# A change to a kernel

A Trainium2 kernel in raw Bass. Each change is traced through the code before it is run; then its result is given, and at the end why.

## The inputs

From the reference program:

~~~python
D_MODEL = 1024
BATCH = 1
SEQ = 256
DEPTH = 1
MEM_LEN = 256
DA_HEADS = 4
DA_QK_DIM = 64
DA_V_DIM = 2 * DA_QK_DIM
DA_QK_WIDTH = DA_HEADS * 2 * DA_QK_DIM
DA_WIDTH = DA_HEADS * DA_V_DIM
Q_BLOCK = 128
HG_HEADS = 4
HG_K = 128
HG_V = 128
HG_WIDTH = HG_HEADS * HG_K
HG_CHUNK = 64
CA_HEADS = 4
CA_DIM = 128
CA_WIDTH = CA_HEADS * CA_DIM
N_BRANCH = 3
IN_WIDTHS = (DA_QK_WIDTH, DA_QK_WIDTH, DA_WIDTH,
             HG_WIDTH, HG_WIDTH, HG_HEADS * HG_V, HG_HEADS * HG_V,
             CA_WIDTH, N_BRANCH * D_MODEL)
IN_TOTAL = sum(IN_WIDTHS)
N_EXPERTS = 16
N_GROUPS = 4
EXPERTS_PER_GROUP = N_EXPERTS // N_GROUPS
TOP_K = 2
D_EXPERT = 512
EPS = 1e-6
kernel_name = "hybrid_diffattn_hgrn2_memxattn_groupmoe"
_drawn_inputs = setup_inputs
def setup_inputs(seed: int = 0) -> dict:
    key = jax.random.key(seed)
    ks = jax.random.split(key, 20)
    f32 = jnp.float32
    D = D_MODEL
    n = lambda k, shape, s: jax.random.normal(k, shape, f32) * s
    return {
        "x": n(ks[0], (BATCH, SEQ, D), 1.0),
        "mem": n(ks[1], (BATCH, MEM_LEN, D), 1.0),
        "g_mix": 1.0 + n(ks[2], (DEPTH, D), 0.02),
        "w_in": n(ks[3], (DEPTH, D, IN_TOTAL), D ** -0.5),
        "da_lambda": n(ks[4], (DEPTH, 4, DA_QK_DIM), 0.1),
        "da_sub_g": 1.0 + n(ks[5], (DEPTH, DA_V_DIM), 0.02),
        "hg_lower_bounds": n(ks[6], (DEPTH, HG_WIDTH), 0.1),
        "hg_out_g": 1.0 + n(ks[7], (DEPTH, HG_V), 0.02),
        "g_mem": 1.0 + n(ks[8], (DEPTH, D), 0.02),
        "w_mem_kv": n(ks[9], (DEPTH, D, 2 * CA_WIDTH), D ** -0.5),
        "w_branch": n(ks[10], (DEPTH, N_BRANCH, DA_WIDTH, D), DA_WIDTH ** -0.5),
        "w_out": n(ks[11], (DEPTH, D, D), 0.5 * D ** -0.5),
        "g_ffn": 1.0 + n(ks[12], (DEPTH, D), 0.02),
        "w_router": n(ks[13], (D, N_EXPERTS), D ** -0.5),
        "router_bias": n(ks[14], (N_EXPERTS,), 0.01),
        "w_exp_gate": n(ks[15], (DEPTH, N_EXPERTS, D, D_EXPERT), D ** -0.5),
        "w_exp_up": n(ks[16], (DEPTH, N_EXPERTS, D, D_EXPERT), D ** -0.5),
        "w_exp_down": n(ks[17], (DEPTH, N_EXPERTS, D_EXPERT, D), 0.5 * D_EXPERT ** -0.5),
        "g_final": 1.0 + n(ks[18], (D,), 0.02),
    }
def setup_inputs(seed=0):
    import zlib
    import numpy as np
    out = dict(_drawn_inputs(seed))
    spreads = {}
    factors = {'da_lambda': 58.724,
     'hg_out_g': 20.341,
     'g_mem': 8.0,
     'g_final': 8.447,
     'da_sub_g': 5.471,
     'g_ffn': 3.359}
    for name, (base, spread) in spreads.items():
        noise = np.random.default_rng([zlib.crc32(name.encode()), seed]).standard_normal(out[name].shape)
        drawn = base * np.exp(spread * noise) if base else spread * noise
        out[name] = __import__('jax').numpy.asarray(drawn.astype(out[name].dtype))
    for name, factor in factors.items():
        out[name] = (out[name] * factor).astype(out[name].dtype)
    return out
~~~

## The kernel

This version passes the check below. Parts that the changes do not touch are left out, as marked.

~~~python
from contextlib import ExitStack
import concourse.bass as bass
from concourse import mybir
ALU = mybir.AluOpType
ACT = mybir.ActivationFunctionType
AX_X = mybir.AxisListType.X
F32 = mybir.dt.float32
F32R = mybir.dt.float32r
I32 = mybir.dt.int32
P = 128
SEQ = 256
TT = SEQ // P
D = 1024
KT = D // P
HEADS = 4
W = 512
WT = W // P
QK = 64
HALF = W
EPS = 1e-6
LAM_INIT = 0.2
NEG = -1.0e30
N_EXPERTS = 16
PAIRS = N_EXPERTS // 2
GROUPS = 4
SLOTS = P // 2
ROUNDS = SEQ // SLOTS
SLOT = 4096
# ... lines 29 to 35 stand in the diff
            "gate_ca0": 12, "gate_ca1": 13}
UNITS = ["hg_f", "hg_q", "hg_i", "hg_g", "da_q", "da_k", "da_v", "mv", "mk", "ca_q",
         "gate_hg0", "gate_hg1", "gate_da0", "gate_da1", "gate_ca0", "w_hg", "gate_ca1",
         "w_da", "w_ca", "w_out0", "w_out1"]
NU = len(UNITS)
TURNED = {"hg_f", "hg_q", "da_q", "da_k", "mk", "ca_q"}
BRANCH = {"w_da": 0, "w_hg": 1, "w_ca": 2}
JOBS = []
for _u in UNITS:
    JOBS += [(_u, 0), (_u, 1)] if _u in BRANCH else [(_u, 0)]
NJ = len(JOBS)
PARTS = [2 if _u in BRANCH else 4 for _u, _ in JOBS]
ACT_JOBS = [n for n, (u, _) in enumerate(JOBS) if u not in BRANCH and not u.startswith("w_out")]
GATE_AT = {"gate_hg0": 0, "gate_hg1": 1, "gate_da0": 2, "gate_da1": 3, "gate_ca0": 4, "gate_ca1": 0}
LEVELS = [0, 1, 2, 4, 8, 16, 32, 64, 128]
NL = len(LEVELS)
HG_STEPS = [[0], [1, 2], [3], [4, 5], [6], [7], [8]]
# ... lines 53 to 71 stand in the diff
        work.append(("ca_t", job - 12))
    if 11 <= job < 11 + HEADS:
        work.append(("ca_s", job - 11))
    if job == 16:
        work += [("da_y", 0), ("da_y", 1)]
# ... lines 77 to 83 stand in the diff
def schedule():
    order = []
    chunks = [(n, q) for n in range(NJ) for q in range(PARTS[n])]
    done = 0
    for n in range(NJ):
        beside = side_work(n - 1) if n else []
        share = -(-len(beside) // PARTS[n])
        early = JOBS[n][0] in BRANCH or JOBS[n][0].startswith("w_out")
        for q in range(PARTS[n]):
            order.append(("part", n, q))
            if q == PARTS[n] - 1 and early:
                order.append(("read", n, 0))
            if done + 4 < len(chunks):
                order.append(("split", *chunks[done + 4]))
            done += 1
            order += [("side", *w) for w in beside[q * share:(q + 1) * share]]
        if not early:
            order.append(("read", n, 0))
    return order
def build(nc, x_in, mem_in, g_mix, w_in, da_lambda, da_sub_g, lower, out_g, g_mem, w_mem_kv,
          w_branch, w_out, g_ffn, w_router, router_bias, w_gate, w_up, w_down, g_final, out):
    with ExitStack() as ctx:
        def sem(name):
            return ctx.enter_context(nc.semaphore(name))
        bank = [ctx.enter_context(nc.psum_tensor(f"bank{i}", [P, 512], F32)) for i in range(8)]
# ... lines 109 to 116 left out
        act_hi = at_("act_hi", 72, KT, SEQ, dt=F32R)
# ... lines 118 to 122 left out
        f_t = at_("f_t", 148, HEADS, SEQ)
        qp_t = at_("qp_t", 152, HEADS, SEQ)
        o_da = at_("o_da", 156, TT, HEADS, P)
        mv = at_("mv", 160, TT, W)
        ks_t = at_("ks_t", 164, HEADS, SEQ)
        at = at_("at", 168, 2 * HEADS, P)
        cross = at_("cross", 172, HEADS, P)
# ... lines 130 to 132 left out
        tmp = at_("tmp", 180, D)
        v_hg = at_("v_hg", 184, TT, W)
        g_hg = at_("g_hg", 188, TT, W)
# ... lines 136 to 142 left out
        sub_gain = at_("sub_gain", 204.25, P)
        hg_gain = at_("hg_gain", 204.75, P)
        small = at_("small", 205.25, 160)
        wr = at_("wr", 205.875, KT, N_EXPERTS)
        bias_r = at_("bias_r", 206.375, N_EXPERTS)
        lower_t = at_("lower_t", 206.4375, HEADS)
        ints = at_("ints", 206.5, SLOTS, dt=I32)
# ... lines 150 to 152 left out
        q_da = at_("q_da", 132, HEADS, SEQ)
        k_da = at_("k_da", 136, HEADS, SEQ)
        mem_hi = at_("mem_hi", 140, KT, SEQ, dt=F32R)
        mem_lo = at_("mem_lo", 120, KT, SEQ, dt=F32R)
        mk_t = at_("mk_t", 144, HEADS, SEQ)
        q_ca = at_("q_ca", 140, HEADS, SEQ)
        merged = at_("merged", 140, TT, D)
        o_hg = at_("o_hg", 148, TT, HEADS, P)
        p_ca_t = at_("p_ca_t", 170, TT, SEQ)
        y_hi = {b: at_(f"y{b}_hi", kib, HEADS, SEQ, dt=F32R) for b, kib in ((1, 164), (0, 188), (2, 184))}
        y_lo = {b: at_(f"y{b}_lo", kib, HEADS, SEQ, dt=F32R) for b, kib in ((1, 172), (0, 192), (2, 148))}
# ... lines 164 to 174 left out
        before = p_da_t[:, 0:P]
        ones = p_da_t[:, P:2 * P]
        slot_no = p_da_t[:, 2 * P:2 * P + SLOTS]
        falling = p_da_t[:, 3 * P - N_EXPERTS:3 * P]
        route = p_da[:, :, :].rearrange("p m s -> p (m s)")
        PAD = N_EXPERTS + 2
        note = route[:, 320:580]
        def route_buf(n, cols=N_EXPERTS):
# ... lines 183 to 190 left out
        ss_h, v_h, y_h, n_h = (small[:, i:i + 8] for i in (32, 40, 48, 56))
# ... lines 192 to 215 left out
        squares_done, normed_ready = sem("squares_done"), sem("normed_ready")
# ... lines 217 to 224 left out
        hgo_done, hgo_read, hgn_ready = sem("hgo_done"), sem("hgo_read"), sem("hgn_ready")
# ... lines 226 to 229 left out
        dao_done, dao_read, dan_ready = sem("dao_done"), sem("dao_read"), sem("dan_ready")
# ... lines 231 to 237 left out
        logits_done, logits_exp, hot_ready, rank_done, routed = (
            sem(n) for n in ("logits_done", "logits_exp", "hot_ready", "rank_done", "routed"))
# ... lines 240 to 242 left out
        gate_sig, expert_act = sem("gate_sig"), sem("expert_act")
# ... lines 244 to 246 left out
        scat_done, scat_read = sem("scat_done"), sem("scat_read")
# ... lines 248 to 284 left out
        def _(sp):
# ... lines 286 to 296 left out
            smalls = gains[1:] + [
                (sub_gain[:, :], bcast(da_sub_g[0])), (hg_gain[:, :], bcast(out_g[0])),
# ... lines 299 to 302 left out
            for dst, src in smalls:
                sp.dma_start(dst, src, allow_slow_non_contiguous=dst.shape[-1] in (HEADS, KT))\
                    .then_inc(small_loaded, 16)
            for n, u in enumerate(UNITS):
# ... lines 307 to 315 left out
                elif u in ("mk", "mv"):
                    src = w_kv_v[:, 0 if u == "mk" else 1]
                elif u in BRANCH:
# ... lines 319 to 323 left out
            def load_quad(quad, first):
                for m in range(6 * QUAD):
# ... lines 326 to 328 left out
                    if isinstance(quad, int) and quad == 0 and m < 8:
                        if m == 0:
                            sp.wait_ge(job_done, jobs_with(UNITS.index("w_hg")))
                            sp.wait_ge(day_done, 2)
                            sp.wait_ge(cao_done, HEADS)
                        elif m < 6:
# ... lines 335 to 343 left out
            sp.wait_ge(routed, 1)
            many = sp.value_load(ints[0:1, 0:1])
# ... lines 346 to 354 left out
        def _(pool):
            steps = [0]
            def then(ins):
                steps[0] += 1
                ins.then_inc(pool_step, 1)
                pool.wait_ge(pool_step, steps[0])
# ... lines 361 to 384 left out
            pool.wait_ge(dao_done, HEADS)
            then(pool.iota(ints[:, 0:SLOTS], pattern=[[1, SLOTS]], base=1, channel_multiplier=0))
            then(pool.tensor_copy(slot_no, ints[:, 0:SLOTS]))
            then(pool.iota(ints[:, 0:N_EXPERTS], pattern=[[-1, N_EXPERTS]], base=N_EXPERTS, channel_multiplier=0))
            then(pool.tensor_copy(falling, ints[:, 0:N_EXPERTS]))
# ... lines 390 to 402 left out
        def _(act):
            steps = [0]
            def then(ins):
                steps[0] += 1
                ins.then_inc(act_step, 1)
                act.wait_ge(act_step, steps[0])
# ... lines 409 to 411 left out
            def squares(src, loaded=None):
                for t in range(TT):
# ... lines 414 to 416 left out
                    act.activation(tmp[:, :], src[:, t, :], ACT.Square, accum_out=ss_x[:, t:t + 1])\
# ... lines 418 to 430 left out
            def round_turned(dst, k0, b, count, gains=None):
                act.wait_ge(turned_done, count)
                if gains is None:
                    last = act.activation(dst[:, k0:k0 + 2, :],
                                          bank[b][:, :].rearrange("p (k s) -> p k s", k=2), ACT.Copy)
                else:
                    for k in range(2):
                        last = act.activation(dst[:, k0 + k, :], bank[b][:, k * SEQ:(k + 1) * SEQ], ACT.Copy,
                                              scale=gains[:, k0 + k:k0 + k + 1])
                last.then_inc(turned_read, 1)
            def norm_tile(src, dst, n):
                act.wait_ge(root_ready, n)
                act.activation(dst[:, 0, :], src[:, 0, :], ACT.Copy, scale=y_x[:, 0:1])\
                    .then_inc(normed_ready, 1)
# ... lines 445 to 449 left out
            for b in range(4):
                round_turned(act_hi, 2 * b, b, b + 1, gain_t[0])
            split_chunk(0, 2)
            split_chunk(0, 3)
            act.wait_ge(lam_ready, 1)
            act.activation(lam_w[:, 2:4], lam_w[:, 0:2], ACT.Exp).then_inc(lam_exp, 1)
            act.activation(lb_w[:, 4:8], lb_w[:, 0:4], ACT.Exp).then_inc(lam_exp, 1)
            def halves(dst):
                return [dst[:, 0:512], dst[:, 512:1024]]
            flat = lambda b: b[:, :, :].rearrange("p a s -> p (a s)")
            copies = {"hg_i": v_hg, "da_q": q_da, "da_k": k_da, "da_v": v_da, "mk": mk_t, "mv": mv, "ca_q": q_ca}
            def read_job(n):
                u, _ = JOBS[n]
                b = [bank[2 * (n % 2)], bank[2 * (n % 2) + 1]]
                act.wait_ge(job_done, n + 1)
                last = None
                if u in copies:
                    for i, d in enumerate(halves(flat(copies[u]))):
                        last = act.activation(d, b[i][:, :], ACT.Copy)
                elif u == "hg_f":
                    for i, d in enumerate(halves(flat(f_t))):
                        last = act.activation(d, b[i][:, :], ACT.Sigmoid)
                elif u in ("hg_q", "hg_g"):
                    if u == "hg_q":
                        act.wait_ge(normed_ready, 4)
                    else:
                        act.wait_ge(raw_free, 1)
                    for i, d in enumerate(halves(flat(qp_t if u == "hg_q" else g_hg))):
                        act.activation(d, b[i][:, :], ACT.Copy)
                    for i, d in enumerate(halves(tmp)):
                        last = act.activation(d, b[i][:, :], ACT.Sigmoid)
                else:
                    if u == "gate_ca1":
                        act.wait_ge(dve_read, 2)
                    for i in range(2):
                        last = act.activation(gates[:, GATE_AT[u], i, :], b[i][:, :], ACT.Sigmoid)
                last.then_inc(act_read, 1)
            for what, n, k in ORDER:
                if what == "split":
                    split_chunk(n, k)
                elif what == "read":
                    if n in ACT_JOBS:
                        read_job(n)
                    if JOBS[n][0].startswith("w_out"):
                        half = int(JOBS[n][0][-1])
                        for t in range(TT):
                            act.wait_ge(x2_ready, 2 * half + t + 1)
                            n_square[0] += 1
                            act.activation(tmp[:, 0:W], x[:, t, half * W:(half + 1) * W], ACT.Square,
                                           accum_out=ss_half[:, 2 * half + t:2 * half + t + 1])\
                                .then_inc(squares_done, 1)
                            act.wait_ge(squares_done, n_square[0])
                elif what == "side":
                    kind = n
                    if kind == "mem_squares":
                        act.wait_ge(mem_loaded, 16)
                        act.wait_ge(normed_ready, 2)
                        squares(mem)
                    if kind == "mem_norm":
                        norm_tile(mem, mem_n, 2)
                    if kind == "mem_t":
                        act.wait_ge(small_loaded, 16 * 8)
# ... lines 512 to 524 stand in the diff
                    if kind == "hg_y":
                        act.wait_ge(hgy_done, k + 1)
                        act.activation(flat(y_hi[1])[:, k * 512:(k + 1) * 512], bank[4 + 2 * k][:, :],
                                       ACT.Copy).then_inc(hgy_read, 1)
                    if kind == "da_s":
                        act.wait_ge(das_max, k + 1)
                        for m in range(2):
                            for t in range(TT):
                                c = slice(0, P) if t == 0 else slice(P, 3 * P)
                                col = 2 * m + t
                                last = act.activation(p_da[:, m, c], p_da[:, m, c], ACT.Exp,
                                                      bias=mx[:, col:col + 1], scale=QK ** -0.5,
                                                      accum_out=sm[:, col:col + 1])
                        last.then_inc(das_exp, 1)
                    if kind == "da_t":
                        act.wait_ge(dat_done, k + 1)
                        act.activation(p_da_t[:, :], bank[7][:, 0:384], ACT.Copy).then_inc(dat_read, 1)
                    if kind == "da_y":
                        act.wait_ge(day_done, k + 1)
                        act.activation(flat(y_hi[0])[:, k * 512:(k + 1) * 512], bank[4 + 2 * k][:, :],
# ... lines 545 to 560 left out
            for b in range(2):
                round_turned(x2_t, 4 + 2 * b, 6 + b, 15 + b, gain_t[2])
# ... lines 563 to 565 left out
            for t in range(TT):
                act.activation(score[:, t, :], bank[t][:, 0:N_EXPERTS], ACT.Exp,
# ... lines 568 to 599 left out
            def round_(r):
                read_pick(r * (PAIRS + 1))
                with act.Fori(0, PAIRS // QUAD) as q:
                    for j in range(QUAD):
                        pair(r, q * QUAD + j)
            round_(0)
            act.wait_ge(routed, 1)
            many = act.value_load(ints[0:1, 0:1])
            with act.If(many > SLOTS):
                with act.Fori(1, ROUNDS) as r:
                    round_(r)
# ... lines 611 to 613 left out
        def _(pe):
# ... lines 615 to 623 left out
            pe.wait_ge(normed_ready, 2)
            turn(normed, range(4), 0)
            def job_part(n, q):
# ... lines 627 to 629 left out
                if q == 0:
# ... lines 631 to 639 left out
                    if u in BRANCH and half == 0:
                        pe.wait_ge(*{0: (day_rest, 2), 1: (hgy_rest, 2), 2: (cao_rest, HEADS)}[BRANCH[u]])
# ... lines 642 to 648 left out
                x_hi, x_lo, kn = act_hi, act_lo, KT
                if u in ("mv", "mk"):
                    x_hi, x_lo = mem_hi, mem_lo
                elif u in BRANCH:
# ... lines 653 to 670 left out
            def hg_p(l):
# ... lines 672 to 678 left out
                for h in range(HEADS):
# ... lines 680 to 694 left out
            def hg_o(t):
# ... lines 696 to 698 left out
                for h in range(HEADS):
# ... lines 700 to 739 left out
            def ca_s(h):
                if h == 0:
                    pe.wait_ge(das_read, HEADS)
# ... lines 743 to 760 left out
            def ca_o(h):
                pe.wait_ge(cat_read, h + 1)
                if h == 0:
                    pe.wait_ge(dao_read, HEADS)
# ... lines 765 to 770 left out
            def turn_merge(half):
                pe.wait_ge(day_rest, 2)
                pe.wait_ge(cao_rest, HEADS)
# ... lines 774 to 794 left out
            def logits(half):
                pe.wait_ge(turned_read, 14 + 2 * half)
                for t in range(TT):
                    for k in range(4 * half, 4 * half + 4):
                        last = pe.matmul(bank[t][:, 0:N_EXPERTS],
                                         x2_t[:, k, t * P:(t + 1) * P], wr[:, k, :],
                                         start=(k == 0), stop=(k == KT - 1))
                if half == 1:
                    last.then_inc(logits_done, 1)
            for what, n, k in ORDER:
                if what == "part":
                    job_part(n, k)
                elif what == "side":
                    kind = n
                    if kind == "mem_t":
                        pe.wait_ge(normed_ready, 4)
                        turn(mem_n, range(4, 8), 4)
                    elif kind == "turn_merge":
                        turn_merge(k)
                    elif kind == "x2_t":
                        turn_x2(0)
                    elif kind == "logits":
                        logits(0)
                    elif kind == "hg_p":
                        hg_p(k)
                    elif kind == "hg_o":
# ... lines 821 to 827 stand in the diff
                        turn_heads(o_hg, k, 4 + 2 * k, hgy_done)
                    elif kind == "da_s":
                        da_s(k)
                    elif kind == "da_t":
                        da_t(k)
                    elif kind == "da_o":
# ... lines 834 to 840 stand in the diff
                        turn_heads(o_da, k, 4 + 2 * k, day_done)
                    elif kind == "ca_s":
                        ca_s(k)
                    elif kind == "ca_t":
                        ca_t(k)
                    elif kind == "ca_o":
                        ca_o(k)
            turn_x2(1)
            logits(1)
            fill(FILL)
            pe.wait_ge(hot_ready, 1)
            pe.wait_ge(consts_made, 3)
            rk = [bank[1][:, 0:N_EXPERTS], bank[1][:, N_EXPERTS:2 * N_EXPERTS], bank[0][:, 0:N_EXPERTS]]
            pe.matmul(rk[0], before, hot[:, 0, :], start=True, stop=True)
            pe.matmul(rk[1], before, hot[:, 1, :], start=True, stop=False)
            pe.matmul(rk[1], ones, hot[:, 0, :], start=False, stop=True).then_inc(rank_done, 1)
            pe.matmul(rk[2], ones, hot[:, 0, :], start=True, stop=False)
            pe.matmul(rk[2], ones, hot[:, 1, :], start=False, stop=True).then_inc(rank_done, 1)
            def pick(g):
# ... lines 860 to 869 left out
            def expert_mm(b, lhs, kind, quad, j, cols=slice(0, W)):
                kn = KT if kind < 2 else WT
                ws = []
                for e in range(2):
# ... lines 874 to 876 left out
                    ws.append(slot[s][:, :].rearrange("p (k n) -> p k n", k=kn))
# ... lines 878 to 882 left out
            def pair(r, q, j):
# ... lines 884 to 888 left out
                pe.wait_ge(scat_read, i * 4 + 1)
# ... lines 890 to 893 left out
                pe.wait_ge(expert_act, i + 1)
# ... lines 895 to 899 left out
                pe.wait_ge(expert_act, i + 2)
# ... lines 901 to 913 left out
                for t in range(TT):
                    for c in range(2):
# ... lines 916 to 918 left out
                        if n >= 1:
                            pe.wait_ge(scat_read, i * 4 + n)
# ... lines 921 to 923 left out
            def round_(r):
                pick(r * (PAIRS + 1))
                with pe.Fori(0, PAIRS // QUAD) as q:
                    for j in range(QUAD):
                        pair(r, q, j)
            fill(1)
            pe.wait_ge(xn_ready, 2)
            round_(0)
            pe.wait_ge(routed, 1)
            many = pe.value_load(ints[0:1, 0:1])
            with pe.If(many > SLOTS):
                with pe.Fori(1, ROUNDS) as r:
                    round_(r)
        @block.vector
        def _(dve):
            steps = [0]
            def then(ins):
                steps[0] += 1
                ins.then_inc(dve_step, 1)
                dve.wait_ge(dve_step, steps[0])
            def flat(b):
                return b[:, :, :].rearrange("p a s -> p (a s)")
            def root(ss, v, y, n, width, ready=None):
                then(dve.tensor_scalar(v, ss, 1.0 / width, EPS, ALU.mult, ALU.add))
                then(dve.tensor_scalar(y.bitcast(I32), v.bitcast(I32), 1, None, ALU.logical_shift_right))
                then(dve.tensor_scalar(y.bitcast(I32), y.bitcast(I32), -1.0, float(0x5f3759df), ALU.mult,
                                       ALU.add))
                for i in range(3):
                    then(dve.tensor_tensor(n, y, y, ALU.mult))
                    then(dve.scalar_tensor_tensor(n, n, -0.5, v, ALU.mult, ALU.mult))
                    then(dve.scalar_tensor_tensor(y, n, 1.5, y, ALU.add, ALU.mult))
                if ready is not None:
                    dve.engine_nop().then_inc(ready, 1)
            def norm_tile(src, dst, n):
                dve.wait_ge(squares_done, n)
                root(ss_x, v_x, y_x, n_x, D, root_ready)
                dve.tensor_scalar(dst[:, 1, :], src[:, 1, :], y_x[:, 1:2], None, ALU.mult)\
                    .then_inc(normed_ready, 1)
            def rest_turned(hi, lo, k0, b, count, gains=None):
                dve.wait_ge(turned_read, count)
                if gains is None:
# ... lines 965 to 979 left out
            for b in range(4):
                rest_turned(act_hi, act_lo, 2 * b, b, b + 1, gain_t[0])
# ... lines 982 to 986 left out
            then(dve.tensor_reduce(lam_w[:, 0:2], prod, AX_X, ALU.add))
# ... lines 988 to 990 left out
            then(dve.tensor_scalar(lam_c, lam_w[:, 4:5], LAM_INIT, None, ALU.add))
# ... lines 992 to 995 left out
            then(dve.tensor_scalar(lb_w[:, 4:8], lb_w[:, 0:4], -1.0, 1.0, ALU.mult, ALU.add))
            def pairs(buf, m):
                return flat(buf).rearrange("p (b r j) -> p b r j", r=2, j=m)
            def double(m, source, target):
                n = HEADS * SEQ // (2 * m)
# ... lines 1001 to 1006 left out
            def job_work(n):
                u, half = JOBS[n]
                b = [bank[2 * (n % 2)], bank[2 * (n % 2) + 1]]
                if u in BRANCH:
# ... lines 1011 to 1015 left out
                    for t in range(TT):
                        if name == "hg":
                            last = dve.tensor_tensor(merged[:, t, cols], b[t][:, :], gate[:, t, :], ALU.mult)
                        else:
                            last = dve.tensor_tensor(tmp[:, t * 512:(t + 1) * 512], b[t][:, :], gate[:, t, :],
# ... lines 1021 to 1023 left out
                    if name != "hg":
                        last = dve.tensor_tensor(merged[:, :, cols], merged[:, :, cols],
                                                 tmp[:, :].rearrange("p (t w) -> p t w", t=TT), ALU.add)
                        last.then_inc(merged_ready, 1)
                        dve.wait_ge(merged_ready, 2 * ["da", "ca"].index(name) + half + 1)
                elif u.startswith("w_out"):
                    dve.wait_ge(job_done, n + 1)
                    cols = slice(int(u[-1]) * HALF, (int(u[-1]) + 1) * HALF)
                    for t in range(TT):
                        dve.tensor_tensor(x[:, t, cols], x[:, t, cols], b[t][:, :], ALU.add)\
                            .then_inc(x2_ready, 1)
                else:
                    done = ACT_JOBS.index(n) + 1
                    if u == "hg_f":
                        dve.wait_ge(act_read, done)
                        for h in range(HEADS):
                            last = dve.tensor_scalar(f_t[:, h, :], f_t[:, h, :], lb_w[:, 4 + h:5 + h],
                                                     lb_w[:, h:h + 1], ALU.mult, ALU.add)
                        then(last)
                        then(dve.tensor_scalar(flat(ks_t), flat(f_t), -1.0, 1.0, ALU.mult, ALU.add))
                    elif u == "hg_q":
                        dve.wait_ge(act_read, done)
                        last = dve.tensor_tensor(flat(qp_t), flat(qp_t), tmp[:, :], ALU.mult)
                        last.then_inc(raw_free, 1)
                        dve.wait_ge(raw_free, 1)
                        dve.engine_nop().then_inc(hg_ready, 1)
                    elif u == "hg_g":
                        dve.wait_ge(act_read, done)
                        then(dve.tensor_tensor(flat(g_hg), flat(g_hg), tmp[:, :], ALU.mult))
# ... lines 1053 to 1071 stand in the diff
            def side(kind, k):
                if kind == "mem_norm":
                    dve.wait_ge(normed_ready, 2)
                    norm_tile(mem, mem_n, 4)
                elif kind == "mem_t":
                    for b in range(4):
                        rest_turned(mem_hi, mem_lo, 2 * b, 4 + b, 5 + b, gain_t[1])
                elif kind == "hg_p":
                    m = LEVELS[k]
                    dve.wait_ge(hgp_done, k + 1)
                    if m == 0:
                        dve.wait_ge(consts_made, 2)
                        for i in range(2):
                            dve.tensor_tensor(at[:, 4 * i:4 * i + 4, :],
                                              bank[4 + i][:, :].rearrange("p (a t) -> p a t", a=4),
                                              ident[:, :].unsqueeze(1).to_broadcast([P, 4, P]), ALU.mult)\
                                .then_inc(hgp_read, 1)
                        then(dve.tensor_tensor(flat(qp_t), flat(qp_t), flat(f_t), ALU.mult))
                    elif m == 128:
                        dve.tensor_copy(flat(cross), bank[4][:, :]).then_inc(hgp_read, 1)
                        return
                    else:
                        mask = masks[:, (k - 1) * 64:k * 64].unsqueeze(1).to_broadcast([P, 8, 64])
                        dve.tensor_tensor(pm[:, :].rearrange("p (a c) -> p a c", a=8),
                                          bank[4][:, :].rearrange("p (a c) -> p a c", a=8), mask, ALU.mult)\
                            .then_inc(hgp_read, 1)
                        dve.wait_ge(hgp_read, k + 2)
                        double(m, totals[m], totals[2 * m])
                    dve.engine_nop().then_inc(hg_ready, 1)
                    if m > 0:
                        right = at[:, :, :].rearrange("p a (b r j) -> p (a b) r j", r=2, j=m)[:, :, 1, :]
                        then(dve.tensor_tensor(right, right, pm[:, :].rearrange("p (b j) -> p b j", j=m),
                                               ALU.add))
                elif kind == "hg_o":
# ... lines 1106 to 1114 stand in the diff
                        dve.wait_ge(dat_done, k)
                    slope = 2.0 ** (-8.0 * (k + 1) / HEADS)
                    for m in range(2):
                        last = dve.scalar_tensor_tensor(p_da[:, m, :], distance[:, :], slope / QK ** -0.5,
                                                        bank[5 + m][:, 0:3 * P], ALU.mult, ALU.add)
                    last.then_inc(das_read, 1)
                    dve.wait_ge(das_read, k + 1)
                    for m in range(2):
                        for t in range(TT):
                            c = slice(0, P) if t == 0 else slice(P, 3 * P)
                            last = dve.reduce_max(mx[:, 2 * m + t:2 * m + t + 1], p_da[:, m, c], AX_X)
                    then(last)
                    dve.tensor_scalar(mx[:, 0:4], mx[:, 0:4], -QK ** -0.5, None, ALU.mult).then_inc(das_max, 1)
                    dve.wait_ge(das_exp, k + 1)
                    then(dve.reciprocal(sm[:, 4:8], sm[:, 0:4]))
                    then(dve.tensor_scalar(sm[:, 6:8], sm[:, 6:8], nlam_c, None, ALU.mult))
                    for t in range(TT):
                        c = slice(0, P) if t == 0 else slice(P, 3 * P)
                        last = dve.tensor_scalar(p_da[:, 0, c], p_da[:, 0, c], sm[:, 4 + t:5 + t], None,
                                                 ALU.mult)
                    then(last)
                    for t in range(TT):
                        c = slice(0, P) if t == 0 else slice(P, 3 * P)
                        last = dve.scalar_tensor_tensor(p_da[:, 0, c], p_da[:, 1, c], sm[:, 6 + t:7 + t],
                                                        p_da[:, 0, c], ALU.mult, ALU.add)
                    last.then_inc(das_ready, 1)
                elif kind == "da_o":
# ... lines 1142 to 1150 stand in the diff
                elif kind in ("hg_y", "da_y"):
                    hg = kind == "hg_y"
                    dve.wait_ge(hgy_read if hg else day_read, k + 1)
                    rest_of_y(int(hg), slice(k * 512, (k + 1) * 512), bank[4 + 2 * k][:, :])\
                        .then_inc(hgy_rest if hg else day_rest, 1)
                elif kind == "ca_o":
                    dve.wait_ge(cao_read, k + 1)
                    rest_of_y(2, slice(k * SEQ, (k + 1) * SEQ), bank[7][:, 0:SEQ]).then_inc(cao_rest, 1)
                elif kind == "ca_s":
                    dve.wait_ge(cas_done, k + 1)
                    then(dve.tensor_reduce(mxc[:, 0:2], bank[5][:, :].rearrange("p (t s) -> p t s", t=TT),
                                           AX_X, ALU.max))
                    dve.tensor_scalar(mxc[:, 0:2], mxc[:, 0:2], -P ** -0.5, None, ALU.mult).then_inc(cas_max, 1)
                    dve.wait_ge(cas_exp, k + 1)
                    then(dve.reciprocal(smc[:, 2:4], smc[:, 0:2]))
                    for t in range(TT):
                        last = dve.tensor_scalar(p_ca[:, t, :], p_ca[:, t, :], smc[:, 2 + t:3 + t], None,
                                                 ALU.mult)
                    last.then_inc(cas_ready, 1)
            for what, n, k in ORDER:
                if what == "split" and chunk_no(n, k) % 2 == 1:
                    split_rest(dve, n, k)
                elif what == "read":
                    job_work(n)
                elif what == "side":
                    side(n, k)
            dve.wait_ge(squares_done, 8)
            then(dve.tensor_tensor(ss_x, ss_half[:, 0:2], ss_half[:, 2:4], ALU.add))
            root(ss_x, v_x, y_x, n_x, D)
            dve.tensor_scalar(nscale, y_x, -1.0, None, ALU.mult).then_inc(root_ready, 1)
            def first_max(src, width, dst):
                top = note[:, 128:130]
                then(dve.tensor_reduce(top, src, AX_X, ALU.max))
# ... lines 1184 to 1187 left out
                then(dve.tensor_reduce(top, dst, AX_X, ALU.max))
                then(dve.tensor_tensor(dst, dst, top.unsqueeze(2).to_broadcast([P, TT, width]), ALU.is_equal))
            dve.wait_ge(logits_exp, 2)
            then(dve.tensor_scalar(score, score, 1.0, None, ALU.add))
            then(dve.reciprocal(score, score))
            then(dve.tensor_tensor(sel, score, bias_r[:, :].unsqueeze(1).to_broadcast([P, TT, N_EXPERTS]),
                                   ALU.add))
            sel_g = sel.rearrange("p t (g e) -> p t g e", g=GROUPS)
            duo = note[:, 0:TT * GROUPS * 6].rearrange("p (t g c) -> p t g c", t=TT, g=GROUPS)
            dve.tensor_tensor(duo[:, :, :, 0:3], sel_g[:, :, :, 0:3], sel_g[:, :, :, 1:4], ALU.add)
            dve.tensor_tensor(duo[:, :, :, 3:5], sel_g[:, :, :, 0:2], sel_g[:, :, :, 2:4], ALU.add)
            then(dve.tensor_tensor(duo[:, :, :, 5:6], sel_g[:, :, :, 0:1], sel_g[:, :, :, 3:4], ALU.add))
            grp = note[:, 64:64 + TT * GROUPS].rearrange("p (t g) -> p t g", t=TT)
            chosen = note[:, 80:80 + TT * GROUPS].rearrange("p (t g) -> p t g", t=TT)
            bar = note[:, 96:96 + TT * GROUPS].rearrange("p (t g) -> p t g", t=TT)
            then(dve.tensor_reduce(grp, duo, AX_X, ALU.max))
            first_max(grp, GROUPS, chosen)
            then(dve.tensor_scalar(bar, chosen, -NEG, NEG, ALU.mult, ALU.add))
            wide = [P, TT, GROUPS, N_EXPERTS // GROUPS]
            msel_g = msel.rearrange("p t (g e) -> p t g e", g=GROUPS)
            then(dve.tensor_tensor(msel_g, sel_g, chosen.unsqueeze(3).to_broadcast(wide), ALU.mult))
            then(dve.tensor_tensor(msel_g, msel_g, bar.unsqueeze(3).to_broadcast(wide), ALU.add))
            first_max(msel, N_EXPERTS, hot1)
            then(dve.scalar_tensor_tensor(msel, hot1, 2.0 * NEG, msel, ALU.mult, ALU.add))
            first_max(msel, N_EXPERTS, eq)
            dve.tensor_tensor(hot, hot1, eq, ALU.add).then_inc(hot_ready, 1)
            dve.wait_ge(hot_ready, 1)
            then(dve.tensor_tensor(comb, score, hot, ALU.mult))
            both = note[:, 128:130]
            then(dve.tensor_reduce(both, comb, AX_X, ALU.add))
            then(dve.reciprocal(both, both))
            then(dve.tensor_tensor(comb, comb, both.unsqueeze(2).to_broadcast([P, TT, N_EXPERTS]), ALU.mult))
# ... lines 1220 to 1230 stand in the diff
                c_v = hot_c.rearrange("p t (e s) -> p t e s", e=2)
                cols = bass.ds(p * 2, 2)
                if picked_before is not None:
                    dve.wait_ge(pick_done, picked_before)
                    dve.wait_ge(hotc_ready, g)
                dve.tensor_tensor(s_v, slot_no.unsqueeze(1).unsqueeze(1).to_broadcast(shape),
                                  slot_of_p[:, :, cols].unsqueeze(3).to_broadcast(shape), ALU.is_equal)\
                    .then_inc(hots_ready, 1)
                dve.wait_ge(hots_ready, g + 1)
                if turned_before is not None:
                    dve.wait_ge(ct_done, turned_before)
                dve.tensor_tensor(c_v, s_v, comb_p[:, :, cols].unsqueeze(3).to_broadcast(shape), ALU.mult)\
                    .then_inc(hotc_ready, 1)
            def pair(r, p):
                i = r * PAIRS + p
                g = r * (PAIRS + 1) + p
                stage(g + 1, p + 1, g * 2 + 2, i + 1)
                dve.wait_ge(gate_sig, i + 1)
                dve.tensor_tensor(sig[:, :], bank[0][:, :], sig[:, :], ALU.mult).then_inc(silu_ready, 1)
                dve.wait_ge(silu_ready, i + 1)
                dve.wait_ge(unit_done, i * 6 + 4)
                dve.tensor_tensor(act_s[:, :], bank[1][:, :], sig[:, :], ALU.mult).then_inc(expert_act, 1)
                for t in range(TT):
                    for c in range(2):
                        cols = slice(c * 512, (c + 1) * 512)
                        dve.wait_ge(scat_done, i * 4 + (2 * t + c + 1))
                        dve.tensor_tensor(x[:, t, cols], x[:, t, cols], bank[4 + c][:, :], ALU.add)\
                            .then_inc(scat_read, 1)
            def round_(r):
# ... lines 1260 to 1271 stand in the diff
                    dve.wait_ge(shifted, r)
                    round_(r)
            dve.wait_ge(scat_read, 4 * PAIRS + 1)
            dve.engine_nop().then_inc(residual_ready, 1)
            dve.wait_ge(squares_done, 10)
            root(ss_x, v_x, y_x, n_x, D)
            dve.wait_ge(gfin_loaded, 16)
            for t in range(TT):
                dve.scalar_tensor_tensor(merged[:, t, :], x[:, t, :], y_x[:, t:t + 1], gain[:, :],
                                         ALU.mult, ALU.mult).then_inc(out_ready, 1)
_INS = ["x", "mem", "g_mix", "w_in", "da_lambda", "da_sub_g", "hg_lower_bounds", "hg_out_g", "g_mem",
        "w_mem_kv", "w_branch", "w_out", "g_ffn", "w_router", "router_bias", "w_exp_gate", "w_exp_up",
        "w_exp_down", "g_final"]
_LAYER = {"w_in", "w_mem_kv", "w_branch", "w_out", "w_exp_gate", "w_exp_up", "w_exp_down"}
def kernel(**inputs):
    import numpy as _np
    import concourse.bacc as _bacc
    from concourse import mybir as _mybir
    from concourse.bass_utils import run_bass_kernel_spmd as _run
    nc = _bacc.Bacc("TRN2", target_bir_lowering=False, num_devices=1)
    arrays, args = {}, []
    for name in _INS:
# ... lines 1294 to 1297 left out
        args.append(nc.dram_tensor(f"in_{name}_dram", a.shape, _mybir.dt.from_np(a.dtype), kind="ExternalInput").ap())
    args.append(nc.dram_tensor("out_dram", (1, SEQ, D), F32, kind="ExternalOutput").ap())
# ... lines 1300 to 1302 left out
~~~

## The check

Each version is built for the chip and then run in the instruction-level simulator with its race detector on. The run must end, and the outputs must be finite and agree with the reference within bounds. A version can fail by a data race, a semaphore race, a deadlock, NaN or inf, wrong values, a read of memory that it has not written, or a refusal by the build. The simulator fills memory that was never written with NaN and refuses most reads of bytes that still belong to an earlier tile. The race detector takes semaphore waits and drains, with what follows from them, as order. Queue order serves between TensorE's matmuls and transposes, except in the row-tile case below; on another engine it does not order a compute instruction's write after an earlier compute instruction's read, whatever the distance. It also counts as data races, when nothing orders them, two engines on one PSUM bank and 32-partition quadrant, reads included; two matmuls from different row tiles of one tiling mode into one bank and quadrant; and two Pool instructions in which different Q7 cores both read or both write the same 16 partitions, the cores being counted from each operand's start partition. A wait on an engine's compute instruction covers its earlier compute instructions. Most reads of SBUF or PSUM bytes last written under another tensor's name are refused, padding included.

## Change 1, to the kernel above

~~~diff
--- before.py
+++ after.py
@@ -29,7 +29,7 @@
 RING = 4
 CHUNK = SLOT // 4
 E_SLOTS = [5, 1, 2, 4, 3, 0, 6, 7]
-FILL = 6
+FILL = 5
 QUAD = 4
 IN_BLOCK = {"hg_f": 4, "hg_q": 3, "hg_i": 5, "hg_g": 6, "da_q": 0, "da_k": 1, "da_v": 2,
             "ca_q": 7, "gate_da0": 8, "gate_da1": 9, "gate_hg0": 10, "gate_hg1": 11,
@@ -53,19 +53,29 @@
 def side_work(job):
     work = []
     if job == 0:
-        work += [("mem_squares", 0), ("mem_norm", 0), ("mem_t", 0)]
+        work.append(("mem_squares", 0))
+    if job == 1:
+        work.append(("mem_norm", 0))
+    if job == 2:
+        work.append(("mem_t", 0))
     if 2 <= job <= 8:
         work += [("hg_p", level) for level in HG_STEPS[job - 2]]
     if job in (9, 10):
         work.append(("hg_o", job - 9))
+    if job == 10:
+        work += [("hg_n", 0), ("hg_n", 1)]
     if job == 11:
-        work += [("hg_y", 0), ("hg_y", 1)]
+        work += [("hg_n", 2), ("hg_n", 3), ("hg_y", 0), ("hg_y", 1)]
     if 8 <= job < 8 + HEADS:
         work.append(("da_o", job - 8))
     if 6 <= job < 6 + HEADS:
         work.append(("da_s", job - 6))
     if 7 <= job < 7 + HEADS:
         work.append(("da_t", job - 7))
+    if job == 12:
+        work += [("da_n", 0), ("da_n", 1), ("da_n", 2)]
+    if job == 13:
+        work += [("da_n", 3)]
     if 13 <= job < 13 + HEADS:
         work.append(("ca_o", job - 13))
     if 12 <= job < 12 + HEADS:
@@ -77,7 +87,7 @@
     if JOBS[job] == ("w_ca", 0):
         work.append(("turn_merge", 0))
     if JOBS[job] == ("w_ca", 1):
-        work += [("nothing", 0), ("turn_merge", 1)]
+        work.append(("turn_merge", 1))
     if JOBS[job][0] == "w_out0":
         work += [("x2_t", 0), ("logits", 0)]
     return work
@@ -512,13 +522,13 @@
                         for b in range(4):
                             round_turned(mem_hi, 2 * b, 4 + b, 5 + b, gain_t[1])
                     if kind == "turn_merge":
+                        for b in (2 * k, 2 * k + 1):
+                            round_turned(act_hi, 2 * b, 4 + b, 9 + b)
                         if k == 1:
                             act.wait_ge(job_done, JOBS.index(("w_ca", 1)) + 1)
                             act.wait_ge(dao_done, HEADS)
                             act.dma_start(gain[:, :], bcast(g_ffn[0])).then_inc(gffn_loaded, 16)
                             act.activation(warm, warm, ACT.Exp)
-                        for b in (2 * k, 2 * k + 1):
-                            round_turned(act_hi, 2 * b, 4 + b, 9 + b)
                     if kind == "x2_t":
                         for b in range(2):
                             round_turned(x2_t, 2 * b, 4 + b, 13 + b, gain_t[2])
@@ -821,7 +831,7 @@
                         hg_o(k)
                     elif kind == "hg_y":
                         if k == 0:
-                            pe.wait_ge(hgn_ready, 1)
+                            pe.wait_ge(hgn_ready, TT)
                             pe.wait_ge(hgo_read, 2)
                         else:
                             pe.wait_ge(das_read, HEADS)
@@ -834,7 +844,7 @@
                         da_o(k)
                     elif kind == "da_y":
                         if k == 0:
-                            pe.wait_ge(dan_ready, 1)
+                            pe.wait_ge(dan_ready, TT)
                             pe.wait_ge(hgy_rest, 1)
                         else:
                             pe.wait_ge(cat_read, HEADS)
@@ -1053,19 +1063,23 @@
                         g8 = flat(g_hg).rearrange("p (a v) -> p a v", v=P)
                         then(dve.tensor_tensor(g8, g8, hg_gain[:, :].unsqueeze(1).to_broadcast([P, 8, P]),
                                                ALU.mult))
-            def head_norm(o, gain_of):
+            def head_norm(step, o, gain_of):
                 fo = o.rearrange("p t h v -> p (t h v)")
-                then(dve.tensor_tensor(tmp[:, :], fo, fo, ALU.mult))
-                then(dve.tensor_reduce(ss_h, tmp[:, :].rearrange("p (a v) -> p a v", v=P), AX_X, ALU.add))
-                root(ss_h, v_h, y_h, n_h, P)
-                if gain_of is None:
-                    then(dve.tensor_scalar(y_h, y_h, 1.0 - LAM_INIT, None, ALU.mult))
-                for t in range(TT):
-                    for h in range(HEADS):
-                        c = t * HEADS + h
-                        g = sub_gain[:, :] if gain_of is None else gain_of[:, t, h * P:(h + 1) * P]
-                        last = dve.scalar_tensor_tensor(o[:, t, h, :], o[:, t, h, :], y_h[:, c:c + 1], g,
-                                                        ALU.mult, ALU.mult)
+                if step == 0:
+                    then(dve.tensor_tensor(tmp[:, :], fo, fo, ALU.mult))
+                    then(dve.tensor_reduce(ss_h, tmp[:, :].rearrange("p (a v) -> p a v", v=P), AX_X, ALU.add))
+                    return None
+                if step == 1:
+                    root(ss_h, v_h, y_h, n_h, P)
+                    if gain_of is None:
+                        then(dve.tensor_scalar(y_h, y_h, 1.0 - LAM_INIT, None, ALU.mult))
+                    return None
+                t = step - 2
+                for h in range(HEADS):
+                    c = t * HEADS + h
+                    g = sub_gain[:, :] if gain_of is None else gain_of[:, t, h * P:(h + 1) * P]
+                    last = dve.scalar_tensor_tensor(o[:, t, h, :], o[:, t, h, :], y_h[:, c:c + 1], g,
+                                                    ALU.mult, ALU.mult)
                 return last
             totals = {1: flat(f_t), 2: tot[:, :], 4: flat(cross), 8: tot[:, :], 16: flat(cross),
                       32: tot[:, :], 64: flat(cross), 128: tot[:, :]}
@@ -1106,9 +1120,12 @@
                     dve.wait_ge(hgo_done, k + 1)
                     dve.tensor_copy(o_hg[:, k].rearrange("p h v -> p (h v)"), bank[4][:, :])\
                         .then_inc(hgo_read, 1)
-                    if k == 1:
+                elif kind == "hg_n":
+                    if k == 0:
                         dve.wait_ge(hgo_read, 2)
-                        head_norm(o_hg, g_hg).then_inc(hgn_ready, 1)
+                    last = head_norm(k, o_hg, g_hg)
+                    if last is not None:
+                        last.then_inc(hgn_ready, 1)
                 elif kind == "da_s":
                     dve.wait_ge(das_done, k + 1)
                     if k >= 1:
@@ -1142,9 +1159,12 @@
                     dve.wait_ge(dao_done, k + 1)
                     dve.tensor_copy(o_da[:, :, k, :], bank[7][:, 0:SEQ].rearrange("p (t v) -> p t v", t=TT))\
                         .then_inc(dao_read, 1)
-                    if k == HEADS - 1:
+                elif kind == "da_n":
+                    if k == 0:
                         dve.wait_ge(dao_read, HEADS)
-                        head_norm(o_da[:, :, :, :], None).then_inc(dan_ready, 1)
+                    last = head_norm(k, o_da, None)
+                    if last is not None:
+                        last.then_inc(dan_ready, 1)
                 elif kind == "turn_merge":
                     for b in (2 * k, 2 * k + 1):
                         rest_turned(act_hi, act_lo, 2 * b, 4 + b, 9 + b)
@@ -1220,11 +1240,6 @@
             dve.wait_ge(rank_done, 1)
             rank = bank[1][:, 0:TT * N_EXPERTS].rearrange("p (t e) -> p t e", t=TT)
             then(dve.scalar_tensor_tensor(slot_of, rank, 1.0, hot, ALU.add, ALU.mult))
-            dve.wait_ge(rank_done, 2)
-            then(dve.reduce_max(note[:, 130:131], bank[0][:, 0:N_EXPERTS], AX_X))
-            dve.tensor_copy(ints[:, 0:1], note[:, 130:131]).then_inc(routed, 1)
-            dve.engine_nop().then_inc(expert_act, 1)
-            dve.engine_nop().then_inc(scat_read, 1)
             def stage(g, p, picked_before, turned_before):
                 shape = [P, TT, 2, SLOTS]
                 s_v = hot_s.rearrange("p t (e s) -> p t e s", e=2)
@@ -1260,12 +1275,18 @@
                 later = not (isinstance(r, int) and r == 0)
                 g0 = r * (PAIRS + 1)
                 stage(g0, 0, g0 * 2 if later else None, r * PAIRS if later else None)
+                if not later:
+                    dve.wait_ge(rank_done, 2)
+                    then(dve.reduce_max(note[:, 130:131], bank[0][:, 0:N_EXPERTS], AX_X))
+                    dve.tensor_copy(ints[:, 0:1], note[:, 130:131]).then_inc(routed, 1)
+                    dve.engine_nop().then_inc(expert_act, 1)
+                    dve.engine_nop().then_inc(scat_read, 1)
                 with dve.Fori(0, PAIRS // QUAD) as q:
                     for j in range(QUAD):
                         pair(r, q * QUAD + j)
+            round_(0)
             dve.wait_ge(routed, 1)
             many = dve.value_load(ints[0:1, 0:1])
-            round_(0)
             with dve.If(many > SLOTS):
                 with dve.Fori(1, ROUNDS) as r:
                     dve.tensor_scalar(slot_of, slot_of, -float(SLOTS), None, ALU.add).then_inc(shifted, 1)
~~~

### Trace

1. Hunks in order.
 - `FILL` 6→5: the number of filler matmuls on PE.
 - `side_work`: `mem_squares`, `mem_norm` and `mem_t` move from job 0 to jobs 0, 1 and 2. New kinds `hg_n` (jobs 10, 11) and `da_n` (jobs 12, 13). The `nothing` entry after `("w_ca", 1)` goes.
 - ACT `turn_merge`: `round_turned` now comes before the `job_done`/`dao_done` waits, the `gain` DMA and the warm Exp.
 - PE: `hgn_ready` and `dan_ready` thresholds 1→`TT`=2.
 - `head_norm`: split into steps 0 to 3, touching `tmp`, `ss_h`, `v_h`, `y_h`, `n_h`, `o_hg` and `o_da`.
 - DVE `hg_o`/`da_o`: the norm moves into `hg_n`/`da_n`.
 - Routing: the `rank_done` 2 wait, the read of `bank[0]`, the write of `ints` and `routed`, and two nops (`expert_act`, `scat_read`) move after the first `stage`. The `routed` wait and `value_load` move after `round_(0)`.

2. Job numbers. `UNITS` 0 to 14 are jobs 0 to 14 (`hg_f` 0, `hg_q` 1, `hg_i` 2, `hg_g` 3). `w_hg` is 15 and 16, `gate_ca1` 17, `w_da` 18 and 19, `w_ca` 20 and 21, `w_out0` 22, `w_out1` 23. `schedule()` uses `beside = side_work(n - 1)` during the parts of job n. It places `("read", n, 0)` after those parts for a unit that is not early.

3. The memory norm's new position, built by hand.
 - n=0: no side work; parts (0,0..3), then read 0.
 - n=1: `side_work(0)` is now only `mem_squares`, share ceil(1/4)=1, so it follows part (1,0). Parts (1,1..3) follow, then read 1.
 - n=2: `side_work(1)` is `mem_norm`, after part (2,0), then the rest and read 2.
 - n=3: `side_work(2)` is `mem_t` followed by `("hg_p", 0)`, since `HG_STEPS[0]` is `[0]`. Share is ceil(2/4)=1, so `mem_t` follows (3,0) and `hg_p` 0 follows (3,1).
 In the passing code all three memory entries were in `side_work(0)`, so they stood after (1,0), (1,1) and (1,2), before read 1.

4. Does anything between those points need the memory norm? ACT runs `read_job(1)` at read 1. Its unit is `hg_q`, so it executes `act.wait_ge(normed_ready, 4)` before `act.activation(d, b[i][:, :], ACT.Copy)`. The wait is perhaps meant to keep the sigmoid from overwriting `tmp` or another buffer too early. The threshold did not change.

5. Who raises `normed_ready` to 4? The printed increments are one in ACT's `norm_tile` and one in DVE's `norm_tile`. The first norm, of x, gives 2: PE waits `pe.wait_ge(normed_ready, 2)` before `turn(normed, ...)`, and both engines wait for 2 around the memory work (`act.wait_ge(normed_ready, 2)`, `dve.wait_ge(normed_ready, 2)`). The memory norm gives the other 2, and PE's `mem_t` uses 4 as "memory normed". The ACT lines that call the first norm are left out, but these thresholds fix the count at 2 before the memory norm.

6. ACT in its own stream: `mem_squares` after (1,0); read 1 waits for 4; `norm_tile(mem, mem_n, 2)` is behind it, in the side slot of n=2. ACT's own increment, one of the two missing, is therefore behind ACT's wait. An engine's instruction stream does not pass a wait that is not met, so the value cannot exceed 3 at read 1.

7. Could DVE supply both missing increments? DVE follows the same `ORDER`. At read 1 `job_work(1)` does `dve.wait_ge(act_read, done)` with `done = ACT_JOBS.index(1) + 1` = 2. `act_read` reaches 2 only at the end of ACT's `read_job(1)`. DVE's `mem_norm` comes after that, so it contributes nothing and `normed_ready` stays at 2. Even if DVE could get there, it adds only one.

8. Could PE free them? PE's printed code only waits on `normed_ready`. `job_part` for later jobs needs banks that ACT reads; whatever its left-out waits are, PE at `mem_t` also waits for 4. The closed wait is ACT on itself, with DVE held on ACT. It does not depend on timing.

9. The norm splits. `hg_n` 0 and 1 stand beside job 11, after `hg_o` 1, and `hg_n` 2 and 3 beside job 12, before `hg_y`. Steps 0 and 1 return None; steps 2 and 3 give t=0 and t=1 and one increment each, total 2 = `TT`, matching PE. `y_h` is kept across steps by `then` in `root`. `da_n` 0 to 2 stand beside job 13, `da_n` 3 beside job 14, and `da_y` beside job 17. `tmp` between step 0's two instructions is ordered by `then`. ACT's printed writes of `tmp` after `hg_g` are only those in the `w_out` reads. This closes.

10. `turn_merge`. Is `act_hi` turned in time now that `nothing` is gone? `turn_merge` 1 stands after part (22,0) and covers k 4 to 7, while part 0 of `w_out0` takes one of four chunks of eight k, that is k 0 and 1. Moving `round_turned` ahead of ACT's wait on `job_done` 22 puts writes of `act_hi` earlier. They still wait `turned_done`; PE's queue has `turn_merge` after all w_ca parts, and the w_ca branch parts use `y_hi`. The merged gain DMA keeps both its waits. No fault is visible.

11. Routing. `stage(0, ...)` needs `slot_of`, which is written under `then` after `rank_done` 1. The `bank[0]` read now follows it. PE's `pair` waits `scat_read` i*4+1 = 1, which the nop after the `routed` copy gives, so the gate product into `bank[0]` comes after the `then`-closed reduce. Whether `pick(0)` touches `bank[0]` is in left-out lines. `value_load` follows `wait_ge(routed, 1)`. `FILL` changes only a filler count.

12. Weighing. The self-wait of steps 4 to 7 is met first, at the second projection job, and on every schedule: ACT waits for `normed_ready` 4 with its own increment behind the wait, and DVE waits for `act_read` 2. The routing move is at most an unproven question much later. The forecast is that the version stops in a deadlock.

Verdict before the run: it deadlocks (chance of passing: 3 in 100).

### Result

The version deadlocked.

~~~text
DeadlockException: Deadlock detected!
simulate(): machine quiescent with 23 timeline(s) still parked — deadlock:
  core 0 I-155: parked on SemWait { wait: SyncWait { sync_type: semaphore, id: 138, ant_name: Some("job_done"), wait_mode: sem_ge_imm, wait_value: Some(4), wait_reg: None }, receive_overhead_ns: 0 }
  core 0 I-1682: parked on SemWait { wait: SyncWait { sync_type: semaphore, id: 139, ant_name: Some("act_read"), wait_mode: sem_ge_imm, wait_value: Some(2), wait_reg: None }, receive_overhead_ns: 12 }
  core 0 I-4451: parked on SemWait { wait: SyncWait { sync_type: semaphore, id: 139, ant_name: Some("act_read"), wait_mode: sem_ge_imm, wait_value: Some(2), wait_reg: None }, receive_overhead_ns: 7 }
  core 0 I-523: parked on SemWait { wait: SyncWait { sync_type: semaphore, id: 114, ant_name: Some("hi_ready"), wait_mode: sem_ge_imm, wait_value: Some(13), wait_reg: None }, receive_overhead_ns: 35 }
[cut]
~~~

## Trying a fix

Steps 3 to 7 of the trace found this fault. The printed `act_read` waits for 2 include DVE's wait for ACT's `read_job(1)`, which stands at `normed_ready` 4; the message is cut before any such line. The repair puts `mem_norm` before read 1. A weaker wait would drop protection. Left in job 2, `mem_t` likely loses its bank order against `hg_p` 0, so `hg_ready` follows it.

~~~diff
--- before.py
+++ after.py
@@ -54,7 +54,5 @@
     work = []
     if job == 0:
-        work.append(("mem_squares", 0))
-    if job == 1:
-        work.append(("mem_norm", 0))
+        work += [("mem_squares", 0), ("mem_norm", 0)]
     if job == 2:
         work.append(("mem_t", 0))
@@ -1057,5 +1055,4 @@
                         last.then_inc(raw_free, 1)
                         dve.wait_ge(raw_free, 1)
-                        dve.engine_nop().then_inc(hg_ready, 1)
                     elif u == "hg_g":
                         dve.wait_ge(act_read, done)
@@ -1091,4 +1088,5 @@
                     for b in range(4):
                         rest_turned(mem_hi, mem_lo, 2 * b, 4 + b, 5 + b, gain_t[1])
+                    dve.engine_nop().then_inc(hg_ready, 1)
                 elif kind == "hg_p":
                     m = LEVELS[k]
~~~

Both halves of the memory norm now precede read 1, so `normed_ready` can reach 4. The first `hg_ready` follows DVE's reads of banks 4 to 7, which themselves wait for ACT's, and its count stays the same. The main risk is `mem_n`, whose place is left out: `mem_t` still comes after reads 1 and 2, which write `qp_t`, `tmp` and `v_hg`. An overlap there could show as a race. Later moves, such as the `bank[0]` read, were also never reached. Chance of passing: 58 in 100.

The patched version passed the check.

The run confirms the cure: with `mem_norm` back before read 1 the deadlock is gone; the patched version was not run on a chip. The norm gives up its later slot, while `mem_t` keeps its own. Moving the first `hg_ready` rests on left-out lines of `hg_p`, was not tested alone, and adds order that no run shows to be needed. "A weaker wait would drop protection" is a guess too, since the place of `mem` is left out.

## Why change 1 failed

The deciding rule comes from the code: in one instruction stream, a wait must not precede an increment that it needs. Before the change `side_work(0)` held `mem_norm`, so both halves of the norm preceded read 1, and that order protected the wait.

A chip would hang too: the Trainium skill's page on debugging hangs names unsatisfiable semaphore waits as a cause.

The trace in hindsight. The verdict was right, and steps 3 to 7 decided it.

Step 10 is false in "PE's queue has `turn_merge` after all w_ca parts". `turn_merge` 0 is in `side_work(20)`, and job 21 has two parts, so it stands after part (21,0), before part (21,1); only `turn_merge` 1 follows them all.

Step 4's purpose for the wait is a guess, since the places of `mem` and `mem_n` are left out. Step 10's k 0 and 1 and its use of `y_hi` by the w_ca parts, step 11's doubt about `pick(0)`, and its placing of the gate product into `bank[0]` behind PE's wait on `scat_read`, rest on left-out lines too. The patched version keeps the split norms, the turn order and the routing move, so the simulator found nothing in them.

To carry over. When a schedule change moves work that increments a semaphore to a later job, list every wait on that semaphore and check, engine by engine, that no increment it needs now stands behind it, either in the same stream or in another engine's stream that is itself held by what follows the wait, as DVE was here by `act_read`.
